# A change to a kernel

A Trainium2 kernel in raw Bass for eight cores. Each change is traced through the code before it is run; then its result is given, and at the end why.

## The inputs

From the reference program:

~~~python
D_MODEL = 1024
BATCH = 8
SEQ = 2048
DEPTH = 1
DEC_BATCH = 128
DEC_SEQ = 8
EPS = 1e-5
W_MIX = D_MODEL
W_CONV = W_MIX // 2
W_SSM = W_MIX - W_CONV
CONV_W = 3
SSM_H = 16
N_GROUPS = W_SSM // SSM_H
STATE_P = 64
D_FF = ((8 * D_MODEL // 3 + 255) // 256) * 256
def setup_inputs(seed: int = 0) -> dict:
    key = jax.random.key(seed)
    ks = jax.random.split(key, 26)
    nrm = jax.random.normal
    lam_im_base = math.pi * jnp.arange(STATE_P, dtype=jnp.float32)
    return {
        'x_prompt': nrm(ks[0], (BATCH, SEQ, D_MODEL), jnp.float32),
        'x_sample': nrm(ks[1], (DEC_BATCH, DEC_SEQ, D_MODEL), jnp.float32),
        'cache_conv': nrm(ks[2], (DEPTH, DEC_BATCH, CONV_W - 1, W_CONV), jnp.float32),
        'state_ssm_re': 0.5 * nrm(ks[3], (DEPTH, DEC_BATCH, N_GROUPS, STATE_P), jnp.float32),
        'state_ssm_im': 0.5 * nrm(ks[4], (DEPTH, DEC_BATCH, N_GROUPS, STATE_P), jnp.float32),
        'norm_mix': 1.0 + 0.02 * nrm(ks[5], (DEPTH, D_MODEL), jnp.float32),
        'w_in': nrm(ks[6], (DEPTH, D_MODEL, 3 * W_CONV + W_SSM), jnp.float32) * D_MODEL ** -0.5,
        'conv_w': nrm(ks[7], (DEPTH, CONV_W, W_CONV), jnp.float32) * CONV_W ** -0.5,
        'ssm_lam_re': -0.5 + 0.01 * nrm(ks[8], (DEPTH, N_GROUPS, STATE_P), jnp.float32),
        'ssm_lam_im': lam_im_base + 0.01 * nrm(ks[9], (DEPTH, N_GROUPS, STATE_P), jnp.float32),
        'ssm_log_dt': jax.random.uniform(ks[10], (DEPTH, N_GROUPS), jnp.float32,
                                         minval=math.log(1e-3), maxval=math.log(1e-1)),
        'ssm_b_re': nrm(ks[11], (DEPTH, N_GROUPS, STATE_P, SSM_H), jnp.float32) * (2 * SSM_H) ** -0.5,
        'ssm_b_im': nrm(ks[12], (DEPTH, N_GROUPS, STATE_P, SSM_H), jnp.float32) * (2 * SSM_H) ** -0.5,
        'ssm_c_re': nrm(ks[13], (DEPTH, N_GROUPS, SSM_H, STATE_P), jnp.float32) * STATE_P ** -0.5,
        'ssm_c_im': nrm(ks[14], (DEPTH, N_GROUPS, SSM_H, STATE_P), jnp.float32) * STATE_P ** -0.5,
        'ssm_d': nrm(ks[15], (DEPTH, W_SSM), jnp.float32),
        'w_glu': nrm(ks[16], (DEPTH, W_SSM, W_SSM), jnp.float32) * W_SSM ** -0.5,
        'b_glu': 0.01 * nrm(ks[17], (DEPTH, W_SSM), jnp.float32),
        'w_out': nrm(ks[18], (DEPTH, W_MIX, D_MODEL), jnp.float32) * W_MIX ** -0.5,
        'norm_ffn': 1.0 + 0.02 * nrm(ks[19], (DEPTH, D_MODEL), jnp.float32),
        'w_gate': nrm(ks[20], (DEPTH, D_MODEL, D_FF), jnp.float32) * D_MODEL ** -0.5,
        'w_up': nrm(ks[21], (DEPTH, D_MODEL, D_FF), jnp.float32) * D_MODEL ** -0.5,
        'w_down': nrm(ks[22], (DEPTH, D_FF, D_MODEL), jnp.float32) * D_FF ** -0.5,
        'norm_final': 1.0 + 0.02 * nrm(ks[23], (D_MODEL,), jnp.float32),
    }
~~~

## The kernel

This version passes the check below. Parts that the changes do not touch are left out, as marked.

~~~python
import math
from contextlib import ExitStack
from itertools import cycle
import numpy as np
import concourse.bass as bass
import concourse.mybir as mybir
from concourse.bass_utils import run_bass_kernel_spmd
F32 = mybir.dt.float32
BF16 = mybir.dt.bfloat16
AF = mybir.ActivationFunctionType
ALU = mybir.AluOpType
MUL, ADD, SUB = ALU.mult, ALU.add, ALU.subtract
NCORES = 8
D = 1024
DFF = 2816
NF = 22
EPS = 1e-5
NPOS = 2176
NTILE = 17
NC_ = 272
NCP = 256
INV2PI = 1.0 / (2.0 * math.pi)
TWO_PI = 6.2831845
MAGIC = 12582912.0
O_LR, O_LI, O_LD = 0, 16, 32
O_I9, O_DREP = 48, 64
NPT = 128
O_BR, O_BI, O_CR, O_CI = 128, 384, 640, 896
NPB = 1152
A_BG, A_CW, A_M, A_EPS, A_HPI, A_IOTA = 0, 4, 16, 18, 19, 20
NPA = 276
CH5 = [(lo, min(lo + 436, NPOS)) for lo in range(0, NPOS, 436)]
W_ORDER = [12, 13, 14, 15, 8, 4, 9, 5, 0, 10, 6, 1, 11, 7, 2, 3]
NWI = 6
SLOT = {m: n % NWI for n, m in enumerate(W_ORDER)}
class Sig:
    def __init__(self, sem, at, known):
        self.sem = sem
        self.at = at
        self.known = known
        self.n = 0
    def up(self, key, by=1):
        self.n += by
        self.at[key] = self.n
        return by
    def __call__(self, key):
        return self.sem, self.at[key] if self.known else 1
class Banks:
    def __init__(self):
        self.holder = [None] * 8
        self.of = {}
    def turn(self, b, key, sig, by):
        was = self.holder[b]
        self.holder[b] = (sig, by)
        self.of[key] = b
        return [] if was is None else [was[0](was[1])]
def build_nc():
    counts = {}
    program(counts, False)
    return program(counts, True)
def program(counts, known):
    nc = bass.Bass("TRN2", target_bir_lowering=False)
    dt_in = lambda n, s: nc.dram_tensor(n, s, F32, kind="ExternalInput").ap()
    dt_out = lambda n, s: nc.dram_tensor(n, s, F32, kind="ExternalOutput").ap()
# ... lines 65 to 69 left out
    g1_d = dt_in("g1", [D])
    g2_d = dt_in("g2", [D])
    g3_d = dt_in("g3", [D])
    win_d = dt_in("win", [16, 128, 1024])
# ... lines 74 to 81 left out
    x1_s = nc.dram_tensor("x1_s", [NPOS, D], F32, kind="Internal").ap()
    with ExitStack() as st, nc.allow_non_contiguous_dma(reason="small param layouts"):
        base = (nc.sbuf_base + 63) // 64 * 64
        room = nc.sbuf_usable_end - base - 64
        st.enter_context(nc.sbuf_tensor("slab", [128, room // 4], F32))
        T = lambda name, off, shape, dt=F32: nc.alloc_sbuf_tensor_at(name, list(shape), dt, offset=base + off)
        PSUM = st.enter_context(nc.psum_tensor("PSUM", [128, 8, 512], F32))
        def sig(name):
            return Sig(st.enter_context(nc.semaphore("s_" + name)), counts.setdefault(name, {}), known)
        XT = T("XT", 0, [128, 8, NPOS], BF16)
        MIX = [T("MIX%d" % k, 34816 + k * 4352, [128, NPOS], BF16) for k in range(8)]
        UB = [T("UB%d" % j, 69632 + j * 4352, [128, NPOS], BF16) for j in range(4)]
        BLT = T("BLT", 87040, [128, 4, 8, 2, 128], BF16)
        WOUT = [T("WOUT%d" % k, o, [128, D], BF16) for k, o in enumerate(
            (133888, 135936, 137984, 140032, 162560 + 4 * 2048, 162560 + 5 * 2048, 162560 + 2 * 2048, 112128))]
        VX = [T("VX%d" % i, 103424 + i * 10880, [128, 10, NC_]) for i in range(2)]
        XR = [T("XR%d" % i, o, [128, D]) for i, o in enumerate((
# ... lines 99 to 101 left out
        XN = [T("XN%d" % i, o, [128, D], BF16) for i, o in enumerate((119808, 121856, 158944, 192384))]
        ZR = [T("Z%d" % i, 125184 + i * 4352, [128, 2, 4, NC_], BF16) for i in range(2)]
        IDF = T("IDF", 123904, [128, 2, 128])
        G1B = T("G1B", 125184, [128, D])
        BDR = T("BDR", 67584, [128, 16, 32])
        NBDI = T("NBDI", 61472 + 2048, [128, 16, 32])
        COS = [T("COS%d" % i, 133888 + i * 8192, [128, 4, NCP]) for i in range(2)]
        SIN = [T("SIN%d" % i, 133888 + i * 8192 + 4096, [128, 4, NCP]) for i in range(2)]
# ... lines 110 to 112 left out
        PARP = T("PARP", 152320, [128, NPB - NPT])
        WIN = [T("WIN%d" % i, 162560 + i * 2048, [128, 8, 128], BF16) for i in range(NWI)]
        WGLU = T("WGLU", 162560, [128, 4, 512], BF16)
        KT = T("KT", 174848, [128, 4, 8, 128], BF16)
        CH = T("CH", 183040, [128, 16, 8, 2, 32], BF16)
        CA = [T("CA0", 60928, [128, 8, NC_])] * 3 + [T("CA3", 103424, [128, 8, NC_])]
        ZN = T("ZN", 150272 + 8192, [128, 2, 16, 16])
        GT = [T("GT%d" % i, 125184 + i * 1024, [128, 436], BF16) for i in range(4)]
        G2B = T("G2B", 69632, [128, D])
        JNK0 = T("JNK0", 67584, [128, D], BF16)
        PB = [T("PB%d" % i, o, [128, 8, 16, 16]) for i, o in enumerate((133888, 142080, 87040, 95232))]
        TB = [T("TB%d" % i, o, [128, 4112], BF16) for i, o in enumerate((53248, 183040))]
        CLR = T("CLR", 34816, [128, 16, 9, 16])
        CLI = T("CLI", 34816 + 9216, [128, 16, 9, 16])
        CLP = T("CLP", 143104, [128, 16, 9, 16])
        q_off = [61472]
        m_off = [199424]
        def qt(name, n=256):
            t = T(name, q_off[0], [128, n])
            q_off[0] += n * 4
            return t
        def mt(name, shape, dt=F32):
            n = 2 if dt == BF16 else 4
            for s in shape[1:]:
                n *= s
            t = T(name, m_off[0], shape, dt)
            m_off[0] = (m_off[0] + n + 31) // 32 * 32
            return t
        bbr, bbi, qb, qd = (qt(n) for n in ("bbr", "bbi", "qb", "qd"))
        PART = mt("PART", [128, NPT])
        PARA = mt("PARA", [128, NPA])
        H0 = mt("H0", [128, 2, 16, 16])
        XC = [mt("XC%d" % i, [128, 436]) for i in range(2)]
        CCH = mt("CCH", [128, 4, 2, 16])
        OSC = mt("OSC", [128, 4, 2, 17])
        IDB = mt("IDB", [128, 128], BF16)
        IDH = [T("IDH%d" % i, 65568 + 256 * i, [128, 128], BF16) for i in range(2)]
        SS = [mt("SS%d" % i, [128, NTILE]) for i in range(3)]
        RS = [mt("RS%d" % i, [128, NTILE]) for i in range(3)]
        L9R = mt("L9R", [128, 16, 9])
        L9I = mt("L9I", [128, 16, 9])
        RR = mt("RR", [128, 16])
        F8 = mt("F8", [128, 16])
        ZPO = mt("ZPO", [128, 2, 16])
# ... lines 157 to 159 left out
        ACT_ = [T("ACT%d" % f, 34816 + f * 4352, [128, NPOS], BF16) for f in range(NF)]
        WD = [T("WD%d" % f, 130560 + f * 2048, [128, D], BF16) for f in range(NF)]
        WGU = [T("WGU%d" % i, 175616 + i * 4096, [128, 2, 8, 128], BF16) for i in range(3)]
        SIL = [T("SIL%d" % i, 187904 + i * 1792, [128, 436]) for i in range(2)]
        G3B = T("G3B", 191488, [128, D])
        X1R = [T("X1R%d" % i, i * 4096, [128, D]) for i in range(4)]
        YO = [T("YO%d" % i, 16384 + i * 4096, [128, D]) for i in range(3)]
        JNK = T("JNK", 28672, [128, D], BF16)
        LDX = [sig("ldx%d" % i) for i in range(10)]
        LDX2 = [sig("ldx2_%d" % i) for i in range(8)]
        LDPT, LDPA, LDG1, LDPP, LDPC, LDH0, LDCC, LDG2, LDG3 = (
            sig(n) for n in ("ldpt", "ldpa", "ldg1", "ldpp", "ldpc", "ldh0", "ldcc", "ldg2", "ldg3"))
        LDW = [sig("ldw%d" % i) for i in range(NWI)]
        LDGLU, LDWO, LDWD = sig("ldglu"), sig("ldwo"), sig("ldwd")
        LDGU = [sig("ldgu%d" % i) for i in range(3)]
        STX = [sig("stx%d" % i) for i in range(8)]
        LDX1 = [sig("ldx1_%d" % i) for i in range(4)]
        STY = [sig("sty%d" % i) for i in range(3)]
        STO = sig("sto")
        TR, PJ, BTP, KTM, EP, ES, YP, GL, WO, GU, DN = (
            sig(n) for n in ("tr", "pj", "btp", "ktm", "ep", "es", "yp", "gl", "wo", "gu", "dn"))
        PA, SQ, RT, XTA, UBA, MKA, KTA, TBA, XCA, HAL, CAA, GEL, ZHA, SGA, SLA = (
            sig(n) for n in ("pa", "sq", "rt", "xta", "uba", "mka", "kta", "tba", "xca", "hal", "caa", "gel",
                             "zha", "sga", "sla"))
        PV, RCP, XNV, XTV, VXV, LV, TPV, MXV, ZNV, GTV, X1V, ACV, Y1V, YOV, KTV, TBV = (
            sig(n) for n in ("pv", "rcp", "xnv", "xtv", "vxv", "lv", "tpv", "mxv", "znv", "gtv", "x1v",
                             "acv", "y1v", "yov", "ktv", "tbv"))
        PP, CHP = (sig(n) for n in ("pp", "chp"))
        BK = Banks()
        pt_ = lambda o, n: PART[:, o:o + n]
        pp_ = lambda o, n: PARP[:, o - NPT:o - NPT + n]
        HPI = PARA[:, A_HPI:A_HPI + 1]
        IOTA = PARA[:, A_IOTA:A_IOTA + NCP]
        M_ = [PARA[:, A_M:A_M + 1], PARA[:, A_M + 1:A_M + 2]]
# ... lines 194 to 199 left out
        tbo = lambda r: TB[r][:, 16:].rearrange("p (m c) -> p m c", c=32)[:, :, 0:16]
        pbo = lambda n: PB[n][:, :, :, :].rearrange("p q a h -> p (q a) h")
        b8 = lambda t: w16(t).unsqueeze(1).to_broadcast([128, 8, 16, 16])
        b16 = lambda t: t[:, :].unsqueeze(2).to_broadcast([128, 16, 16])
        h16 = lambda o: pp_(o, 256).rearrange("p (a h) -> p a h", h=16)
        w16 = lambda t: t[:, :].rearrange("p (a h) -> p a h", h=16)
        c4 = lambda o: h16(o).unsqueeze(2).to_broadcast([128, 16, 9, 16])
        l4 = lambda t: t[:, :, :].unsqueeze(3).to_broadcast([128, 16, 9, 16])
        kv = lambda b: PSUM[:, b, :].rearrange("p (j s h) -> p j s h", j=4, s=8)
        idf, idg = IDF[:, 0, :], IDF[:, 1, :]
        caf = [t[:, :, :].rearrange("p s c -> p (s c)") for t in CA]
        flat = lambda v: v[:, :, :].rearrange("p s c -> p (s c)")
        xt_sig = lambda ci, t, hh: XTV if hh == 1 and (ci == 1 or t % 2) else XTA
        ub_sig = lambda j: UBA
        last_q = lambda t: min(q for q in range(5) if CH5[q][1] >= (t + 1) * 128)
        need_t = lambda q: (CH5[q][1] + 127) // 128
        def tensor(e):
            eight = cycle(range(8))
            four = cycle(range(4))
            def tr(ci, t):
                i = t % 4
                e.wait_ge(*XNV((ci, t)))
                if ci == 0 and t == 0:
                    e.wait_ge(*PP("idb"))
                for hh in range(2):
                    b = next(eight)
                    for w in BK.turn(b, ("tr", ci, t, hh), xt_sig(ci, t, hh), (ci, t, hh)):
                        e.wait_ge(*w)
                    for kk in range(4):
                        k = hh * 4 + kk
                        mm = e.matmul(PSUM[:, b, kk * 128:(kk + 1) * 128], lhsT=XN[i][:, k * 128:(k + 1) * 128],
                                      rhs=IDB[:, :], start=True, stop=True)
                    mm.then_inc(TR.sem, TR.up((ci, t, hh)))
            def xt_ready(ci, q):
                t = need_t(q) - 1
                e.wait_ge(*XTA((ci, t, 0)))
                e.wait_ge(*xt_sig(ci, t, 1)((ci, t, 1)))
                if t > 0:
                    e.wait_ge(*xt_sig(ci, t - 1, 1)((ci, t - 1, 1)))
            def proj(ring, m, q, by, key):
                lo, hi = CH5[q]
                i = SLOT[m]
                b = next(ring)
                if q == 0:
                    e.wait_ge(*LDW[i](m))
                for w in BK.turn(b, ("pj", m, q), by, key):
                    e.wait_ge(*w)
                for k in range(8):
                    mm = e.matmul(PSUM[:, b, 0:hi - lo], lhsT=WIN[i][:, k, :], rhs=XT[:, k, lo:hi],
                                  start=(k == 0), stop=(k == 7))
                mm.then_inc(PJ.sem, PJ.up((m, q)))
            def cx(j, q):
                proj(four, 8 + j, q, XCA, (j, q))
                proj(four, 4 + j, q, VXV, (j, q))
            def bm(j):
                e.wait_ge(*TPV((j, 0)))
                for q in range(5):
                    proj(four, j, q, MXV, (j, q))
            def e_prompt(j):
                e.wait_ge(*MKA((j, 3)))
                e.wait_ge(*ub_sig(j)((j, 4)))
                for k in range(4):
                    for w in BK.turn(4 + k, ("e", j, k), LV, ("s2", j, k // 2)):
                        e.wait_ge(*w)
                for ri in range(2):
                    for s in range(8):
                        for k in range(4):
                            mm = e.matmul(PSUM[:, 4 + k, ri * NCP:(ri + 1) * NCP],
                                          lhsT=BLT[32 * k:32 * k + 32, j, 7 - s, ri, :],
                                          rhs=UB[j][32 * k:32 * k + 32, s * NC_:s * NC_ + NCP],
                                          start=(s == 0), stop=(s == 7), tile_position=(32 * k, 0),
                                          skip_group_check=True)
                mm.then_inc(EP.sem, EP.up(j))
            def e_sample():
                for k in range(4):
                    for w in BK.turn(4 + k, ("es", k), ZNV, "last"):
                        e.wait_ge(*w)
                for j in range(4):
                    for ri in range(2):
                        col = (ri * 4 + j) * 16
                        for s in range(8):
                            for k in range(4):
                                mm = e.matmul(PSUM[:, 4 + k, col:col + 16],
                                              lhsT=BLT[32 * k:32 * k + 32, j, 7 - s, ri, :],
                                              rhs=UB[j][32 * k:32 * k + 32, s * NC_ + NCP:(s + 1) * NC_],
                                              start=(s == 0), stop=(s == 7), tile_position=(32 * k, 0),
                                              skip_group_check=True)
                mm.then_inc(ES.sem, ES.up("es"))
            def b_table(j, ring):
                e.wait_ge(*PV("tb1"))
# ... lines 290 to 301 left out
            def k_table():
                b = next(four)
                for w in BK.turn(b, "kt", KTA, "last"):
                    e.wait_ge(*w)
# ... lines 306 to 314 left out
                mm.then_inc(KTM.sem, KTM.up("kt"))
            def y_out(j, ring):
                z = ZR[j % 2]
                e.wait_ge(*LV(("p1", j, 1)))
                e.wait_ge(*ZHA(("h", j)))
                if j == 0:
                    e.wait_ge(*KTA("last"))
                    e.wait_ge(*CHP("last"))
                for s in range(8):
                    b = next(ring)
                    for w in BK.turn(b, ("y", j, s), GEL, (j, s)):
                        e.wait_ge(*w)
                    for tau in range(s + 1):
                        e.matmul(PSUM[:, b, 0:NC_], lhsT=KT[:, j, tau, :],
                                 rhs=UB[j][:, (s - tau) * NC_:(s - tau + 1) * NC_], start=(tau == 0), stop=False,
                                 skip_group_check=True)
                    for ri in range(2):
                        for k in range(4):
                            mm = e.matmul(PSUM[32 * k:32 * k + 32, b, 0:NC_], lhsT=CH[:, 4 * j + k, s, ri, :],
                                          rhs=z[:, ri, k, :], start=False, stop=(ri == 1),
                                          tile_position=(0, 32 * k), skip_group_check=True)
                    mm.then_inc(YP.sem, YP.up((j, s)))
            def glu(q):
                lo, hi = CH5[q]
                e.wait_ge(*GEL((3, (hi - 1) // NC_)))
                for m in range(4):
                    b = next(eight)
                    for w in BK.turn(b, ("gl", q, m), SGA, (q, m)):
                        e.wait_ge(*w)
                    for k in range(4):
                        mm = e.matmul(PSUM[:, b, 0:hi - lo], lhsT=WGLU[:, k, m * 128:(m + 1) * 128],
                                      rhs=MIX[4 + k][:, lo:hi], start=(k == 0), stop=(k == 3))
                    mm.then_inc(GL.sem, GL.up((q, m)))
            def w_out(t):
                e.wait_ge(*GTV((last_q(t), 3)))
                for half in range(2):
                    b = next(eight)
                    for w in BK.turn(b, ("wo", t, half), X1V, (t, half)):
                        e.wait_ge(*w)
                    for k in range(8):
                        mm = e.matmul(PSUM[:, b, :], lhsT=MIX[k][:, t * 128:(t + 1) * 128],
                                      rhs=WOUT[k][:, half * 512:(half + 1) * 512], start=(k == 0), stop=(k == 7))
                    mm.then_inc(WO.sem, WO.up((t, half)))
# ... lines 358 to 387 left out
                xt_ready(0, q)
                for j in range(4):
                    proj(eight, 12 + j, q, ub_sig(j), (j, q))
            b_table(0, eight)
            e_prompt(0)
            k_table()
            for q in range(5):
                cx(0, q)
                if q < 3:
                    b_table(q + 1, four)
            for i in range(4):
                if i:
                    bm(i - 1)
                    y_out(i - 1, four)
                if i < 3:
                    for q in range(4):
                        cx(i + 1, q)
                    e_prompt(i + 1)
                    cx(i + 1, 4)
            e_sample()
            y_out(3, four)
            bm(3)
            e.wait_ge(*LDGLU(3))
            for q in range(5):
                glu(q)
            e.wait_ge(*LDWO(6))
            for t in range(NTILE):
                w_out(t)
                if t >= 3:
                    tr(1, t - 3)
            tr(1, 14)
            gate_up(0, 0)
            tr(1, 15)
            gate_up(0, 1)
            tr(1, 16)
            for q in range(2, 5):
                gate_up(0, q)
            for f in range(1, NF):
                for q in range(5):
                    gate_up(f, q)
            for t in range(NTILE):
                down(t)
        def scalar(e):
            def sq(ci, t, x, junk):
                e.activation(out=junk, in_=x, func=AF.Square, accum_out=SS[ci][:, t:t + 1]).then_inc(
                    SQ.sem, SQ.up((ci, t)))
            def rt(ci, t, n):
                e.wait_ge(*SQ((ci, t + n - 1)))
                e.activation(out=RS[ci][:, t:t + n], in_=SS[ci][:, t:t + n], func=AF.Sqrt, scale=1.0 / D,
                             bias=PARA[:, A_EPS:A_EPS + 1]).then_inc(RT.sem, RT.up((ci, t)))
            def sq0(t):
                e.wait_ge(*LDX[t % 10](("x", t)))
                if t:
                    e.wait_ge(*SQ((0, t - 1)))
                sq(0, t, XR[t % 10][:, :], JNK0[:, :])
            def xt(ci, t, hh):
                b = BK.of["tr", ci, t, hh]
                e.wait_ge(*TR((ci, t, hh)))
                e.copy(out=XT[:, hh * 4:hh * 4 + 4, t * 128:(t + 1) * 128],
                       in_=PSUM[:, b, :].rearrange("p (k c) -> p k c", k=4)).then_inc(XTA.sem, XTA.up((ci, t, hh)))
            def xts(ci, t):
                for hh in range(2):
                    if xt_sig(ci, t, hh) is XTA:
                        xt(ci, t, hh)
            def ub(j, q):
                lo, hi = CH5[q]
                b = BK.of["pj", 12 + j, q]
                e.wait_ge(*PJ((12 + j, q)))
                e.copy(out=UB[j][:, lo:hi], in_=PSUM[:, b, 0:hi - lo]).then_inc(UBA.sem, UBA.up((j, q)))
            def ubs(q):
                for j in range(4):
                    ub(j, q)
            def mask(j, g):
                b = BK.of["bt", j, g]
                e.wait_ge(*BTP((j, g)))
                if (j, g) == (0, 0):
                    e.wait_ge(*PV("tb1"))
                e.copy(out=BLT[:, j, 2 * g:2 * g + 2, :, :].rearrange("p q r s -> p (q r s)"),
                       in_=PSUM[:, b, :]).then_inc(MKA.sem, MKA.up((j, g)))
            def masks(j):
                for g in range(4):
                    mask(j, g)
            def angles(j):
                if j < 2:
                    e.wait_ge(*PV("cli" if j else "tb0"))
                if j >= 2:
                    e.wait_ge(*LV(("sm", j - 2, 1)))
                for k in range(4):
                    pr = 4 * j + k
                    e.activation(out=SIN[j % 2][:, k, :], in_=IOTA, func=AF.Copy, scale=F8[:, pr:pr + 1]).then_inc(
                        TBA.sem, TBA.up(("a", j, k)))
            def sines(j):
                c, s = t3(COS[j % 2]), t3(SIN[j % 2])
                e.wait_ge(*TBV(("t", j)))
                e.activation(out=c, in_=s, func=AF.Abs).then_inc(TBA.sem, TBA.up(("abs", j)))
                e.wait_ge(*TBA(("abs", j)))
                e.activation(out=c, in_=c, func=AF.Sin, scale=-TWO_PI, bias=HPI).then_inc(TBA.sem, TBA.up(("cos", j)))
                e.activation(out=s, in_=s, func=AF.Sin, scale=TWO_PI).then_inc(TBA.sem, TBA.up(("sin", j)))
            def xc(j, q):
                lo, hi = CH5[q]
                b = BK.of["pj", 8 + j, q]
                e.wait_ge(*PJ((8 + j, q)))
                if (j, q) > (0, 1):
                    e.wait_ge(*VXV((j, q - 2) if q >= 2 else (j - 1, q + 3)))
                e.copy(out=XC[(5 * j + q) % 2][:, 0:hi - lo], in_=PSUM[:, b, 0:hi - lo]).then_inc(
                    XCA.sem, XCA.up((j, q)))
            def halo(j):
                v = VX[j % 2]
                e.wait_ge(*VXV((j, 4)))
                e.copy(out=v[:, 0:2, 1:NCP], in_=v[:, 8:10, 0:NCP - 1]).then_inc(HAL.sem, HAL.up(("h", j)))
                e.mul(out=v[:, 0:2, 0:1], in_=PARA[:, 0:2].unsqueeze(2), mul=0.0).then_inc(HAL.sem, HAL.up(("z", j)))
                e.copy(out=v[:, 0:2, NCP:NC_], in_=CCH[:, j, :, :]).then_inc(HAL.sem, HAL.up(("c", j)))
                e.copy(out=OSC[:, j, :, :], in_=v[:, 8:10, NCP - 1:NC_]).then_inc(HAL.sem, HAL.up(("o", j)))
            def tap(j):
                if j == 0:
                    e.wait_ge(*BTP((3, 3)))
                    e.wait_ge(*KTM("kt"))
                elif j < 3:
                    e.wait_ge(*MXV((j - 1, 4)))
                else:
                    e.wait_ge(*TPV((2, 0)))
                    e.wait_ge(*HAL(("o", 2)))
                e.activation(out=caf[j], in_=flat(VX[j % 2])[:, 2 * NC_:], func=AF.Copy,
                             scale=PARA[:, A_CW + 3 * j + 2:A_CW + 3 * j + 3]).then_inc(CAA.sem, CAA.up(j))
            def z_const(i):
                e.mul(out=ZR[i][:, :, :, 0:1], in_=PARA[:, 0:8].rearrange("p (a b c) -> p a b c", a=2, b=4),
                      mul=0.0).then_inc(ZHA.sem, ZHA.up(("c", i)))
            def z_h0(j):
                if j >= 2:
                    e.wait_ge(*YP((j - 2, 7)))
                e.copy(out=ZR[j % 2][:, :, :, NCP:NC_], in_=H0[:, :, 4 * j:4 * j + 4, :]).then_inc(
                    ZHA.sem, ZHA.up(("h", j)))
            def gelu(j):
                if j == 2:
                    e.wait_ge(*MXV((2, 4)))
                for s in range(8):
                    b = BK.of["y", j, s]
                    e.wait_ge(*YP((j, s)))
                    e.activation(out=MIX[4 + j][:, s * NC_:(s + 1) * NC_], in_=PSUM[:, b, 0:NC_],
                                 func=AF.Gelu_apprx_tanh).then_inc(GEL.sem, GEL.up((j, s)))
# ... lines 528 to 627 left out
                    xc(i + 1, 0)
                    xc(i + 1, 1)
                    if i:
                        z_h0(i + 1)
                    sines(i + 1)
                    xc(i + 1, 2)
                    xc(i + 1, 3)
            gelu(3)
            for q in range(5):
                lo, hi = CH5[q]
                for m in range(4):
                    b = BK.of["gl", q, m]
                    e.wait_ge(*GL((q, m)))
                    if q:
                        e.wait_ge(*GTV((q - 1, m)))
                    e.activation(out=GT[m][:, 0:hi - lo], in_=PSUM[:, b, 0:hi - lo], func=AF.Sigmoid,
                                 bias=PARA[:, A_BG + m:A_BG + m + 1]).then_inc(SGA.sem, SGA.up((q, m)))
            for t in range(NTILE):
                e.wait_ge(*X1V((t, 1)))
                if t >= 4:
                    e.wait_ge(*TR((1, t - 4, 1)))
                sq(1, t, X2[t % 8][:, :], XN[t % 4][:, :])
                rt(1, t, 1)
                if t >= 3:
                    xts(1, t - 3)
            def silu(f, q):
                lo, hi = CH5[q]
                n = 5 * f + q
                b = BK.of["gu", f, q, 0]
                e.wait_ge(*GU((f, q, 0)))
                if n >= 2:
                    e.wait_ge(*ACV(((n - 2) // 5, (n - 2) % 5)))
                e.activation(out=SIL[n % 2][:, 0:hi - lo], in_=PSUM[:, b, 0:hi - lo], func=AF.Silu).then_inc(
                    SLA.sem, SLA.up((f, q)))
            xts(1, 14)
            for q in range(5):
                silu(0, q)
                if q < 2:
                    xts(1, 15 + q)
# ... lines 667 to 673 left out
        def vector(e):
            def tt(o, a, b, op, key, *after):
                for k in after:
                    e.wait_ge(*PV(k))
                e.tensor_tensor(out=o, in0=a, in1=b, op=op).then_inc(PV.sem, PV.up(key))
            def rnd(o, a, key, *after):
                for k in after:
                    e.wait_ge(*PV(k))
                e.tensor_scalar(out=o, in0=a, scalar1=MAGIC, scalar2=MAGIC, op0=ADD, op1=SUB).then_inc(
                    PV.sem, PV.up(key))
            def less1(o, a, key, *after):
                for k in after:
                    e.wait_ge(*PV(k))
                e.tensor_scalar(out=o, in0=a, scalar1=-1.0, scalar2=None, op0=ADD).then_inc(PV.sem, PV.up(key))
            def quot0(p, lr, li, s0, s1):
                tt(s0, lr, lr, MUL, p + "s0")
                tt(s1, li, li, MUL, p + "s1")
                tt(s0, s0, s1, ADD, p + "s", p + "s1")
                e.wait_ge(*PV(p + "s"))
                e.reciprocal(out=s0, in_=s0).then_inc(PV.sem, PV.up(p + "r"))
            def quot1(p, nr, Li, lr, li, o_r, o_i, s0, s1, *after):
                tt(o_r, nr, lr, MUL, p + "a", p + "r", *after)
                tt(s1, Li, li, MUL, p + "b")
                tt(o_i, Li, lr, MUL, p + "e")
                tt(o_r, o_r, s1, ADD, p + "c", p + "b")
                tt(s1, nr, li, MUL, p + "f", p + "c")
                tt(o_r, o_r, s0, MUL, p + "qr", p + "c")
                tt(o_i, o_i, s1, SUB, p + "g", p + "f")
                tt(o_i, o_i, s0, MUL, p + "qi", p + "g")
            def rcp(ci, t, n):
                e.wait_ge(*RT((ci, t)))
                e.reciprocal(out=RS[ci][:, t:t + n], in_=RS[ci][:, t:t + n]).then_inc(RCP.sem, RCP.up((ci, t)))
            def xn0(t, n=2):
                rcp(0, t, n)
                e.wait_ge(*RCP((0, t)))
                for u in range(t, t + n):
                    if u == 0:
                        e.wait_ge(*LDG1(0))
                    if u >= 4:
                        e.wait_ge(*TR((0, u - 4, 1)))
                    e.scalar_tensor_tensor(out=XN[u % 4][:, :], in0=XR[u % 10][:, :], scalar=RS[0][:, u:u + 1],
                                           in1=G1B[:, :], op0=MUL, op1=MUL).then_inc(XNV.sem, XNV.up((0, u)))
            def xn1(t):
                rcp(1, t, 1)
                e.wait_ge(*RCP((1, t)))
                e.scalar_tensor_tensor(out=XN[t % 4][:, :], in0=X2[t % 8][:, :], scalar=RS[1][:, t:t + 1],
                                       in1=G2B[:, :], op0=MUL, op1=MUL).then_inc(XNV.sem, XNV.up((1, t)))
            def xt(ci, t):
                if xt_sig(ci, t, 1) is XTA:
                    return
                b = BK.of["tr", ci, t, 1]
                e.wait_ge(*TR((ci, t, 1)))
                e.tensor_copy(out=XT[:, 4:8, t * 128:(t + 1) * 128],
                              in_=PSUM[:, b, :].rearrange("p (k c) -> p k c", k=4)).then_inc(
                    XTV.sem, XTV.up((ci, t, 1)))
            def turn(j):
                e.wait_ge(*TBA(("a", j, 3)))
                e.tensor_scalar(out=t3(COS[j % 2]), in0=t3(SIN[j % 2]), scalar1=MAGIC, scalar2=MAGIC, op0=ADD,
                                op1=SUB).then_inc(TBV.sem, TBV.up(("r", j)))
            def unturn(j):
                e.wait_ge(*TBV(("r", j)))
                e.tensor_tensor(out=t3(SIN[j % 2]), in0=t3(SIN[j % 2]), in1=t3(COS[j % 2]), op=SUB).then_inc(
                    TBV.sem, TBV.up(("t", j)))
            def vx(j, q):
                lo, hi = CH5[q]
                b = BK.of["pj", 4 + j, q]
                e.wait_ge(*PJ((4 + j, q)))
                e.wait_ge(*XCA((j, q)))
                if j == 1 and q == 0:
                    e.wait_ge(*TR((0, 16, 1)))
                if j >= 2 and q == 0:
                    e.wait_ge(*HAL(("o", j - 2)))
                e.tensor_tensor(out=flat(VX[j % 2])[:, 2 * NC_ + lo:2 * NC_ + hi], in0=PSUM[:, b, 0:hi - lo],
                                in1=XC[(5 * j + q) % 2][:, 0:hi - lo], op=MUL).then_inc(VXV.sem, VXV.up((j, q)))
            def mix(j, q):
                lo, hi = CH5[q]
                b = BK.of["pj", j, q]
                if (j, q) == (0, 0):
                    e.wait_ge(*CHP("last"))
                e.wait_ge(*PJ((j, q)))
                e.tensor_tensor(out=MIX[j][:, lo:hi], in0=PSUM[:, b, 0:hi - lo], in1=caf[j][:, lo:hi],
                                op=MUL).then_inc(MXV.sem, MXV.up((j, q)))
            def taps(j, k):
                vf = flat(VX[j % 2])
                if k == 1:
                    e.wait_ge(*HAL(("c", j)))
                    e.wait_ge(*CAA(j))
                else:
                    e.wait_ge(*TPV((j, 1)))
                e.scalar_tensor_tensor(out=caf[j], in0=vf[:, k * NC_:k * NC_ + 8 * NC_],
                                       scalar=PARA[:, A_CW + 3 * j + k:A_CW + 3 * j + k + 1], in1=caf[j], op0=MUL,
                                       op1=ADD).then_inc(TPV.sem, TPV.up((j, k)))
            def scan_part(j, hk, part):
                c, s, z = COS[j % 2], SIN[j % 2], ZR[j % 2]
                ks = slice(2 * hk, 2 * hk + 2)
                cb = c[:, ks, :].unsqueeze(1).to_broadcast([128, 2, 2, NCP])
                sn = s[:, ks, :].unsqueeze(1).to_broadcast([128, 2, 2, NCP])
                ev = PSUM[:, 4 + 2 * hk:6 + 2 * hk, :].rearrange("p k (r c) -> p r k c", r=2)
                if part == 0:
# ... lines 773 to 787 left out
                if part == 2:
                    e.wait_ge(*LV(("b", j, hk)))
                    for ri in range(2):
                        for kk in range(2):
                            pr = 4 * j + 2 * hk + kk
                            e.tensor_tensor_scan(out=S1[:, ri, kk, :], data0=RR[:, pr:pr + 1].to_broadcast([128, NCP]),
                                                 data1=S3[:, ri, kk, :], initial=0.0, op0=MUL, op1=ADD).then_inc(
                                LV.sem, LV.up(("sc" if ri + kk == 2 else (ri, kk), j, hk)))
                if part == 3:
                    e.wait_ge(*LV(("sc", j, hk)))
                    e.tensor_tensor(out=f4(S2), in0=f4(S1), in1=cb, op=MUL).then_inc(LV.sem, LV.up(("cm", j, hk)))
                    e.tensor_tensor(out=f4(S3), in0=f4(S1), in1=sn, op=MUL).then_inc(LV.sem, LV.up(("sm", j, hk)))
                if part == 4:
# ... lines 801 to 806 left out
                    two = (((S2, 0), (S3, 1), SUB), ((S3, 0), (S2, 1), ADD))
                    for ri, (a, b, op) in enumerate(two):
                        e.tensor_tensor(out=z[:, ri, ks, 1:NCP], in0=a[0][:, a[1], :, 0:NCP - 1],
                                        in1=b[0][:, b[1], :, 0:NCP - 1], op=op).then_inc(
                            LV.sem, LV.up(("z%d" % ri, j, hk)))
                        e.tensor_tensor(out=ZPO[:, ri, 4 * j + 2 * hk:4 * j + 2 * hk + 2],
                                        in0=a[0][:, a[1], :, NCP - 1], in1=b[0][:, b[1], :, NCP - 1],
                                        op=op).then_inc(LV.sem, LV.up(("p%d" % ri, j, hk)))
            def first_half(i):
                scan_part(i, 0, 0)
                vx(i, 4)
                mix(i - 1, 0)
                mix(i - 1, 1)
                scan_part(i, 0, 1)
                mix(i - 1, 2)
                scan_part(i, 0, 2)
                mix(i - 1, 3)
                mix(i - 1, 4)
                scan_part(i, 0, 3)
                if i < 3:
# ... lines 827 to 830 left out
            def act(f, q):
                lo, hi = CH5[q]
                b = BK.of["gu", f, q, 1]
                if f == 12 and q == 0:
                    for u in range(10, 16):
                        e.wait_ge(*STX[u % 8](u))
                e.wait_ge(*GU((f, q, 1)))
                e.wait_ge(*SLA((f, q)))
                e.tensor_tensor(out=ACT_[f][:, lo:hi], in0=PSUM[:, b, 0:hi - lo],
                                in1=SIL[(5 * f + q) % 2][:, 0:hi - lo], op=MUL).then_inc(ACV.sem, ACV.up((f, q)))
# ... lines 841 to 917 left out
            vx(0, 4)
            for i in range(4):
                if i:
                    first_half(i)
                scan_part(i, 1, 0)
                scan_part(i, 1, 1)
                if i < 3:
                    vx(i + 1, 0)
                scan_part(i, 1, 2)
                if i < 3:
                    vx(i + 1, 1)
                scan_part(i, 1, 3)
                if i < 3:
                    taps(i, 1)
                    vx(i + 1, 2)
                scan_part(i, 1, 4)
                if i < 3:
                    taps(i, 0)
                    vx(i + 1, 3)
            es = PSUM[:, 4:8, 0:128].rearrange("p k (r j b) -> p r j k b", r=2, j=4)
            z4 = lambda ri: ZN[:, ri, :, :].rearrange("p (j k) b -> p j k b", j=4)
            l8 = lambda t: t[:, :, 8].unsqueeze(2).to_broadcast([128, 16, 16])
            s_a = S1[:, 0, 0, :].rearrange("p (a b) -> p a b", a=16)
            s_b = S1[:, 0, 1, :].rearrange("p (a b) -> p a b", a=16)
            e.wait_ge(*LV(("p1", 3, 1)))
            e.wait_ge(*ES("es"))
            for ri, (c0, c1, op) in enumerate(((L9R, L9I, SUB), (L9I, L9R, ADD))):
                if ri:
                    e.wait_ge(*ZNV(("s", 0)))
                e.tensor_tensor(out=s_a, in0=H0[:, 0, :, :], in1=l8(c0), op=MUL).then_inc(ZNV.sem, ZNV.up(("a", ri)))
                e.tensor_tensor(out=s_b, in0=H0[:, 1, :, :], in1=l8(c1), op=MUL).then_inc(ZNV.sem, ZNV.up(("b", ri)))
                e.wait_ge(*ZNV(("b", ri)))
                e.tensor_tensor(out=ZN[:, ri, :, :], in0=s_a, in1=s_b, op=op).then_inc(ZNV.sem, ZNV.up(("s", ri)))
                e.wait_ge(*ZNV(("s", ri)))
                for j in range(4):
                    e.tensor_tensor(out=z4(ri)[:, j], in0=z4(ri)[:, j], in1=es[:, ri, j], op=ADD).then_inc(
                        ZNV.sem, ZNV.up("last" if (ri, j) == (1, 3) else (ri, j)))
            taps(3, 1)
            taps(3, 0)
            for q in range(5):
                mix(3, q)
            for q in range(5):
                lo, hi = CH5[q]
                e.wait_ge(*GL((q, 3)))
                for m in range(4):
                    e.wait_ge(*SGA((q, m)))
                    e.tensor_tensor(out=MIX[4 + m][:, lo:hi], in0=MIX[4 + m][:, lo:hi], in1=GT[m][:, 0:hi - lo],
                                    op=MUL).then_inc(GTV.sem, GTV.up((q, m)))
            e.wait_ge(*LDG2(0))
            for t in range(NTILE):
                x = X2[t % 8]
                e.wait_ge(*LDX2[t % 8](t))
                for half in range(2):
                    b = BK.of["wo", t, half]
                    xs = x[:, half * 512:(half + 1) * 512]
                    e.wait_ge(*WO((t, half)))
                    e.tensor_tensor(out=xs, in0=PSUM[:, b, :], in1=xs, op=ADD).then_inc(X1V.sem, X1V.up((t, half)))
                if t:
                    xn1(t - 1)
                if t >= 3:
# ... lines 978 to 1002 left out
        def gpsimd(e):
            def load_win(n):
                i, m = n % NWI, W_ORDER[n]
                if n >= NWI:
                    e.wait_ge(*PJ((W_ORDER[n - NWI], 4)))
                e.dma_start(out=WIN[i][:, :, :].rearrange("p k c -> p (k c)"), in_=win_d[m]).then_inc(
                    LDW[i].sem, LDW[i].up(m, 16))
            def load_gu(f):
                if f >= 3:
                    e.wait_ge(*GU((f - 3, 4, 1)))
                e.dma_start(out=WGU[f % 3][:, :, :, :].rearrange("p a k c -> p (a k c)"), in_=wgu_d[f]).then_inc(
                    LDGU[f % 3].sem, LDGU[f % 3].up(f, 16))
            def load_wd(f):
                e.dma_start(out=WD[f][:, :], in_=wd_d[f]).then_inc(LDWD.sem, LDWD.up(f, 16))
            def load_wout(k):
                e.dma_start(out=WOUT[k][:, :], in_=wout_d[k]).then_inc(LDWO.sem, LDWO.up(k, 16))
# ... lines 1019 to 1070 left out
            for i in range(4):
# ... lines 1072 to 1080 left out
                if i == 2:
# ... lines 1082 to 1088 left out
                    e.wait_ge(*HAL(("o", 2)))
                    e.wait_ge(*TPV((2, 0)))
                    load_wout(7)
            e.wait_ge(*YP((3, 7)))
# ... lines 1093 to 1096 left out
            load_gu(2)
            e.wait_ge(*STO(0))
            e.wait_ge(*TR((1, 14, 1)))
            e.wait_ge(*XNV((1, 16)))
# ... lines 1101 to 1107 left out
        def sync(e):
            def load_x(t):
                if t >= 10:
                    e.wait_ge(*XNV((0, t - 10)))
                e.dma_start(out=XR[t % 10][:, :], in_=x_d[t * 128:(t + 1) * 128, :]).then_inc(
                    LDX[t % 10].sem, LDX[t % 10].up(("x", t), 16))
            def load_x2(t):
                e.dma_start(out=X2[t % 8][:, :], in_=x_d[t * 128:(t + 1) * 128, :]).then_inc(
                    LDX2[t % 8].sem, LDX2[t % 8].up(t, 16))
            def load_x1(t):
                e.dma_start(out=X1R[t % 4][:, :], in_=x1_s[t * 128:(t + 1) * 128, :]).then_inc(
                    LDX1[t % 4].sem, LDX1[t % 4].up(t, 16))
            load_x(0)
            load_x(1)
            e.dma_start(out=G1B[:, :], in_=g1_d.partition_broadcast(128)).then_inc(LDG1.sem, LDG1.up(0, 16))
            load_x(2)
            load_x(3)
            e.dma_start(out=PARP[:, 0:512], in_=parb_d[:, NPT:O_CR]).then_inc(LDPP.sem, LDPP.up(0, 16))
            for t in range(4, NTILE):
                load_x(t)
            e.dma_start(out=PARP[:, 512:1024], in_=parb_d[:, O_CR:NPB]).then_inc(LDPC.sem, LDPC.up(0, 16))
            e.dma_start(out=H0[:, :, :, :].rearrange("p a b c -> p (a b c)"), in_=h0_d).then_inc(
                LDH0.sem, LDH0.up(0, 16))
            e.dma_start(out=CCH[:, :, :, :].rearrange("p a b c -> p (a b c)"), in_=cch_d).then_inc(
                LDCC.sem, LDCC.up(0, 16))
            e.wait_ge(*LV(("sm", 3, 1)))
            load_x2(0)
            load_x2(1)
            e.wait_ge(*MXV((3, 4)))
            e.wait_ge(*HAL(("o", 3)))
            e.dma_start(out=conv_o, in_=OSC[:, :, :, :].rearrange("p a b c -> p (a b c)")).then_inc(
                STO.sem, STO.up(1, 16))
            e.wait_ge(*LV(("p1", 3, 1)))
            e.dma_start(out=zp_o, in_=ZPO[:, :, :].rearrange("p a b -> p (a b)")).then_inc(STO.sem, STO.up(2, 16))
            e.wait_ge(*ZNV("last"))
            e.dma_start(out=zn_o, in_=ZN[:, :, :, :].rearrange("p a b c -> p (a b c)")).then_inc(
                STO.sem, STO.up(0, 16))
            e.dma_start(out=G2B[:, :], in_=g2_d.partition_broadcast(128)).then_inc(LDG2.sem, LDG2.up(0, 16))
            for t in range(2, 8):
                load_x2(t)
            for t in range(NTILE):
                e.wait_ge(*X1V((t, 1)))
                e.dma_start(out=x1_s[t * 128:(t + 1) * 128, :], in_=X2[t % 8][:, :]).then_inc(
                    STX[t % 8].sem, STX[t % 8].up(t, 16))
                if t >= 2 and t + 6 < NTILE:
                    e.wait_ge(*STX[(t - 2) % 8](t - 2))
                    e.wait_ge(*XNV((1, t - 2)))
                    load_x2(t + 6)
            e.wait_ge(*TR((1, 15, 1)))
            e.dma_start(out=G3B[:, :], in_=g3_d.partition_broadcast(128)).then_inc(LDG3.sem, LDG3.up(0, 16))
            for t in range(9, NTILE):
                e.wait_ge(*STX[t % 8](t))
            e.wait_ge(*GU((NF - 1, 4, 1)))
            for t in range(3):
                load_x1(t)
            for t in range(NTILE):
                if t + 3 < NTILE:
                    if t:
                        e.wait_ge(*YOV(t - 1))
# ... lines 1167 to 1170 left out
            for t in range(NTILE - 3, NTILE):
                e.wait_ge(*STY[t % 3](t))
            e.wait_ge(*STO(0))
        with nc.Block() as block:
            block.tensor(tensor)
# ... lines 1176 to 1180 left out
_NC_CACHE = {}
def kernel(x_prompt, x_sample, cache_conv, state_ssm_re, state_ssm_im,
# ... lines 1183 to 1189 left out
    def pl(a):
        a = f(a).reshape((16, 2, 64) + np.shape(a)[3:])
        a = np.moveaxis(a, 0, 2)
        return a.reshape(128, -1)
# ... lines 1194 to 1200 left out
    parb = np.concatenate([
        pl(ssm_lam_re), pl(ssm_lam_im), ld_p, np.tile(np.arange(16, dtype=np.float32), (128, 1)),
# ... lines 1203 to 1256 left out
~~~

## The check

Each version is built for the chip and then run in the instruction-level simulator with its race detector on. The run must end, and the outputs must be finite and agree with the reference within bounds. A version can fail by a data race, a semaphore race, a deadlock, NaN or inf, wrong values, a read of memory that it has not written, or a refusal by the build. The simulator fills memory that was never written with NaN and refuses most reads of bytes that still belong to an earlier tile.

## Change 1, to the kernel above

~~~diff
--- before.py
+++ after.py
@@ -216,6 +216,7 @@
         def tensor(e):
             eight = cycle(range(8))
             four = cycle(range(4))
+            upper = cycle(range(4, 8))
             def tr(ci, t):
                 i = t % 4
                 e.wait_ge(*XNV((ci, t)))
@@ -251,9 +252,10 @@
             def cx(j, q):
                 proj(four, 8 + j, q, XCA, (j, q))
                 proj(four, 4 + j, q, VXV, (j, q))
-            def bm(j):
-                e.wait_ge(*TPV((j, 0)))
-                for q in range(5):
+            def bm(j, qs=range(5)):
+                if j < 3:
+                    e.wait_ge(*TPV((j, 0)))
+                for q in qs:
                     proj(four, j, q, MXV, (j, q))
             def e_prompt(j):
                 e.wait_ge(*MKA((j, 3)))
@@ -404,9 +406,10 @@
                         cx(i + 1, q)
                     e_prompt(i + 1)
                     cx(i + 1, 4)
+            bm(3, range(4))
+            y_out(3, upper)
             e_sample()
-            y_out(3, four)
-            bm(3)
+            bm(3, (4,))
             e.wait_ge(*LDGLU(3))
             for q in range(5):
                 glu(q)
@@ -750,6 +753,8 @@
                 b = BK.of["pj", j, q]
                 if (j, q) == (0, 0):
                     e.wait_ge(*CHP("last"))
+                if (j, q) == (3, 0):
+                    e.wait_ge(*TPV((3, 0)))
                 e.wait_ge(*PJ((j, q)))
                 e.tensor_tensor(out=MIX[j][:, lo:hi], in0=PSUM[:, b, 0:hi - lo], in1=caf[j][:, lo:hi],
                                 op=MUL).then_inc(MXV.sem, MXV.up((j, q)))
@@ -934,13 +939,16 @@
                 if i < 3:
                     taps(i, 0)
                     vx(i + 1, 3)
+            taps(3, 1)
+            taps(3, 0)
+            for q in range(4):
+                mix(3, q)
             es = PSUM[:, 4:8, 0:128].rearrange("p k (r j b) -> p r j k b", r=2, j=4)
             z4 = lambda ri: ZN[:, ri, :, :].rearrange("p (j k) b -> p j k b", j=4)
             l8 = lambda t: t[:, :, 8].unsqueeze(2).to_broadcast([128, 16, 16])
             s_a = S1[:, 0, 0, :].rearrange("p (a b) -> p a b", a=16)
             s_b = S1[:, 0, 1, :].rearrange("p (a b) -> p a b", a=16)
             e.wait_ge(*LV(("p1", 3, 1)))
-            e.wait_ge(*ES("es"))
             for ri, (c0, c1, op) in enumerate(((L9R, L9I, SUB), (L9I, L9R, ADD))):
                 if ri:
                     e.wait_ge(*ZNV(("s", 0)))
@@ -948,14 +956,13 @@
                 e.tensor_tensor(out=s_b, in0=H0[:, 1, :, :], in1=l8(c1), op=MUL).then_inc(ZNV.sem, ZNV.up(("b", ri)))
                 e.wait_ge(*ZNV(("b", ri)))
                 e.tensor_tensor(out=ZN[:, ri, :, :], in0=s_a, in1=s_b, op=op).then_inc(ZNV.sem, ZNV.up(("s", ri)))
-                e.wait_ge(*ZNV(("s", ri)))
+            e.wait_ge(*ES("es"))
+            e.wait_ge(*ZNV(("s", 1)))
+            for ri in range(2):
                 for j in range(4):
                     e.tensor_tensor(out=z4(ri)[:, j], in0=z4(ri)[:, j], in1=es[:, ri, j], op=ADD).then_inc(
                         ZNV.sem, ZNV.up("last" if (ri, j) == (1, 3) else (ri, j)))
-            taps(3, 1)
-            taps(3, 0)
-            for q in range(5):
-                mix(3, q)
+            mix(3, 4)
             for q in range(5):
                 lo, hi = CH5[q]
                 e.wait_ge(*GL((q, 3)))
@@ -1133,8 +1140,14 @@
             e.wait_ge(*LV(("sm", 3, 1)))
             load_x2(0)
             load_x2(1)
+            e.wait_ge(*ES("es"))
+            e.dma_start(out=G2B[:, :], in_=g2_d.partition_broadcast(128)).then_inc(LDG2.sem, LDG2.up(0, 16))
+            for t in range(2, 6):
+                load_x2(t)
             e.wait_ge(*MXV((3, 4)))
             e.wait_ge(*HAL(("o", 3)))
+            load_x2(6)
+            load_x2(7)
             e.dma_start(out=conv_o, in_=OSC[:, :, :, :].rearrange("p a b c -> p (a b c)")).then_inc(
                 STO.sem, STO.up(1, 16))
             e.wait_ge(*LV(("p1", 3, 1)))
@@ -1142,9 +1155,6 @@
             e.wait_ge(*ZNV("last"))
             e.dma_start(out=zn_o, in_=ZN[:, :, :, :].rearrange("p a b c -> p (a b c)")).then_inc(
                 STO.sem, STO.up(0, 16))
-            e.dma_start(out=G2B[:, :], in_=g2_d.partition_broadcast(128)).then_inc(LDG2.sem, LDG2.up(0, 16))
-            for t in range(2, 8):
-                load_x2(t)
             for t in range(NTILE):
                 e.wait_ge(*X1V((t, 1)))
                 e.dma_start(out=x1_s[t * 128:(t + 1) * 128, :], in_=X2[t % 8][:, :]).then_inc(
~~~

### Trace

1. The diff by hunk.
 - `upper = cycle(range(4, 8))`: a ring over PSUM banks 4 to 7.
 - `bm`: takes `qs`, and for j = 3 drops the tensor-side wait on `TPV`.
 - Tensor tail: `bm(3, range(4))`, `y_out(3, upper)`, `e_sample()`, `bm(3, (4,))`.
 - `mix`: gains a wait on `TPV((3, 0))` at (3, 0).
 - Vector: `taps(3, ·)` and `mix(3, 0..3)` move ahead of the ZN block; the `ES` wait moves between the ZN products and the adds; `mix(3, 4)` follows.
 - Sync: the `G2B` load and `load_x2(2..5)` go after `ES`, `load_x2(6)` and `(7)` after `MXV((3, 4))`. All of them now precede the `conv_o`, `zp_o` and `zn_o` stores.

2. Banks. Before the tail, `y_out(2, four)` used banks 0 to 3 twice, so `bm(3, range(4))` waits on `GEL((2, 4..7))`. `gelu(2)` needs `MXV((2, 4))`, which vector issues in `first_half(3)`, earlier than the new code. `y_out(3, upper)` at s = 0..3 takes banks 4 to 7 from `e(3, k)` and waits on `LV(("s2", 3, k // 2))`; at s = 4..7 it waits on `GEL((3, 0..3))`. `e_sample` waits on `GEL((3, 4..7))`. `bm(3, (4,))` gets the bank of `pj(3, 0)` and waits on `MXV((3, 0))`. Each turn waits for the reader of its predecessor, so no collision appears.

3. Is there a cycle? Vector at the `ES` wait needs `e_sample`, which needs `GEL((3, 7))`, hence `YP((3, 7))`. `y_out(3)` needs `LV(("p1", 3, 1))` and `ZHA(("h", 3))`, neither of which waits on `ES`. `bm(3, 0..3)` needs no mix of j = 3. `mix(3, 0..3)` sits before the wait, which feeds `bm(3, (4,))`. Sync waits on `ES`, then `MXV((3, 4))`, both reachable. No loop forms.

4. Does the dropped `TPV` wait expose `caf[3]`? The projection writes only PSUM and reads WIN and XT. The `caf[3]` read is in `mix`, and `e.wait_ge(*TPV((3, 0)))` stands there before (3, 0); vector is FIFO, so (3, 1..4) follow it. `q == 0` is still inside `range(4)`, so the `LDW` wait remains. Closed.

5. ZN arithmetic. `ZNV` counts a0, b0, s0, a1, b1, s1 = 1 to 6, then adds 7 to 14. The wait on `ZNV(("s", 0))` before ri = 1 protects `s_a` and `s_b`; `ZNV(("s", 1))` = 6 covers both ZN halves before the adds. The adds take one PSUM input, as before. Sound.

6. `YP((3, 7))` formerly fired after `e_sample`; now it fires before it. Gpsimd waits on it, then runs four omitted lines and `load_gu(2)`. WGU[2] is 183808..187904, inside CH, which only `y_out` reads. The omitted loads are not visible and are not guessed at.

7. G2B is 69632..73728, over UB0 (69632..73984). Last UB readers are `y_out` and `e_sample`, and matmuls complete in program order, so `ES` covers both. The X2 offsets are in omitted lines; whether `ES` suffices for X2[2..5] cannot be settled here. X2 semaphores are one per slot, so no counts mix. STO keeps its order: 16, 32, 48.

8. What followed from the old position of those loads? Formerly, `zn_o` was issued, then `G2B`, then `load_x2(2..7)`, all on sync. ZN is at 150272 + 8192 = 158464 with 2·16·16·4 = 2048 bytes, so 158464..160512. XN[2] is at 158944, 2048 bytes, so 158944..160992. They share 158944..160512.

9. Who next writes XN[2]? On scalar, `sq(1, t, X2[t % 8][:, :], XN[t % 4][:, :])` at t = 2 writes its square junk there, and `xn1(2)` writes it on vector later. What keeps `sq(1, 2)` behind the `zn_o` read of ZN? Its waits are `X1V((2, 1))` only, since t < 4 skips `TR`. `X1V((2, 1))` follows vector's `LDG2(0)`, `LDX2[2](2)` and `WO((2, 1))`.

10. In the old order both `LDG2` and `LDX2[2]` belonged to DMAs issued after `zn_o` on the same queue. The Trainium skill's DMA page says that on one engine's queue a later descriptor's completion guarantees that an earlier one has finished reading, not writing. ZN is a read side, so with transfers spread over the same 16 engines that order protected it.

11. In the new order `G2B` and `load_x2(0..7)` all precede `zn_o`, so their semaphores say nothing about it. Other routes: `WO` leads to `GTV`, `GL` and `LDWO(6)`; `GL` on banks 4 to 7 leads to `ZNV("last")`, which allows `zn_o` to be issued but does not show that it has read. Gpsimd's printed `STO(0)` wait comes after `load_gu(2)` and gates later loads, not scalar. Sync's next loads, `load_x2(8)` onward, need `X1V((2, 1))` and `XNV((1, 0))` and feed only t = 8 and later. A scalar-side `STO(0)` wait among lines 528 to 627 would sit before `gelu(3)`, which `zn_o` itself depends on through `ES`, so it could not be there. Of the route to `LDWO(6)`, gpsimd lines are unseen; no printed line orders it after `zn_o`.

12. Are the other stores affected similarly? OSC and ZPO lie in the `mt` area from 199424 upward and are not overlaid by XN. XN[0] and XN[1] (119808, 121856) lie on VX1, whose readers `taps(3, ·)`, `tap(3)` and `halo(3)` finish ahead of `X1V` through vector waits. XN[3] (192384) lies in CH, whose last reader is `y_out(3)`, ahead of `WO`.

13. Weighing. Banks, waits and the `TPV` move hold up. The one fault is the store of ZN to `zn_o` against the scalar write of XN[2] at t = 2: moving the sync loads ahead of the store removed the only printed order between them. In time the store likely ends first, so values would stay right, but nothing orders the accesses. A race detector should report it: a data race in SBUF is expected. The residual doubt is the unseen gpsimd lines.

Verdict before the run: it fails with a data race (chance of passing: 12 in 100).

### Result

The version failed with a data race.

~~~text
RaceCondition: Single-core race (core 0)
WRITE(XN2_87) without proper synchronization with prior op READ(ZN_114) that updates s_sto to 48, but this WRITE only waited on s_sto >= 0. The prior op is SDMA packets on HWDGE queue of SP (qSPDynamicHW) engines 0,1,2,3,4,5,6,7,8,9,10,11,12,13,14,15 (#33 on engine 0).
Prior Instruction I-8161 :  SP DMACopy out=[dt.float32@zno_set:[[512, 128], [1, 512]]] in=[dt.float32@ZN_114_set:[[512, 128], [1, 512]]] queue=qSPDynamicHW mode=Copy oob_is_err=True cce_op=AluOpType.bypass single_packet=False ant_dge_precooked=True  update:S[s_sto]+=16
Current Instruction I-6236 : ACT Activation out=[dt.bfloat16@XN2_87_set:[[1024, 128], [1, 1024]], dt.float32@SS1_145_set+2:[[17, 128], [1, 1]]] in=[dt.float32@X2_2_79_set:[[1024, 128], [1, 1024]], 0, 1, 0] func=ActivationFunctionType.Square  update:S[s_sq]++1
~~~

## Trying a fix

Step 11 found it: the prior READ(ZN_114) is the `zn_o` store, raising s_sto to 48; the current WRITE(XN2_87) is scalar's `sq(1, 2, ...)`, waiting on s_sto >= 0. A scalar wait on `STO(0)` at t = 2 restores the lost order and keeps the early loads.

~~~diff
--- before.py
+++ after.py
@@ -650,4 +650,6 @@
                 if t >= 4:
                     e.wait_ge(*TR((1, t - 4, 1)))
+                if t == 2:
+                    e.wait_ge(*STO(0))
                 sq(1, t, X2[t % 8][:, :], XN[t % 4][:, :])
                 rt(1, t, 1)
~~~

`STO(0)` is 48, the full sum of the three stores, so `zn_o` has read ZN before scalar overwrites it; `xn1(2)` follows through `RT((1, 2))`. No cycle forms: the stores need `MXV((3, 4))`, `HAL(("o", 3))` and `ZNV("last")`, none of which needs t = 2. The risk left is a second race behind this one, in the unseen X2 offsets or gpsimd lines; it looks small. Chance of passing: 88 in 100.

The patched version passed the check.

The pass confirms that scalar's wait at t = 2 closes the race and that the stores complete without a deadlock. It cures the fault and keeps the whole change; the version was not run on a chip. Scalar's work from t = 2 now also waits for `conv_o` and `zp_o`, since the three stores share `STO`. Putting `load_x2(2)` back behind the `zn_o` store should serve too, at the price of that load's early issue; that is untested.

## Why change 1 failed

The rule that decides the case is the Trainium skill's DMA page together with the byte overlap in the code: a later descriptor's completion shows that an earlier one in the same queue of the same engine has finished reading. Before the change, `LDG2(0)` and `LDX2[2](2)` carried that order to scalar through `X1V((2, 1))`. All of these DMAs run on the same 16 engines, so each full load count covered the store's read on every engine. Once their loads are issued first, the order has to come from another wait, such as one on the store's own full count.

On a chip the write could reach `ZN` before a late store reads it; how often is not run.

The trace in hindsight. The forecast was right, and by the real cause. Steps 8 to 11 decided it, and they hold. The failing run settled the doubt left over the unseen gpsimd lines: no order came from there. Steps 6 and 7 rested on left-out lines, the gpsimd loads and the `X2` offsets; the patched version keeps those parts, and its pass shows no fault there in the simulator.

To carry over. When loads are moved ahead of a store on one DMA queue, check which later writes over the store's source were ordered only through those loads' semaphores, and whether another wait still orders them: one on the store's own full count, or one on the full count of a DMA issued later on that queue whose engines include all those of the store.
